# A change to a kernel

A Trainium2 kernel in raw Bass. Each change is traced through the code before it is run; then its result is given, and at the end why.

## The inputs

From the reference program:

~~~python
D_MODEL = 1024
BATCH = 1
SEQ = 1024
DEPTH = 2
GRID_W = 64
CTX_LEN = 256
N_EVEN = (DEPTH + 1) // 2
N_ODD = DEPTH // 2
N_MOD = 6
EPS = 1e-6
POOL_WINDOWS = (2, 4, 8, 16)
N_POOL = 4
POOL_GROUP = 3 * D_MODEL // 16
POOL_WIDTH = N_POOL * POOL_GROUP
FOURIER_WIDTH = D_MODEL // 4
AB_WIDTH = POOL_WIDTH + FOURIER_WIDTH
HEAD_DIM = 64
N_Q_HEADS = D_MODEL // 128
N_KV_HEADS = N_Q_HEADS // 4
GQA_GROUP = N_Q_HEADS // N_KV_HEADS
WINDOW = 128
BLOCK = 128
ROPE_THETA = 10000.0
RWKV_HEADS = D_MODEL // 128
RWKV_WIDTH = RWKV_HEADS * HEAD_DIM
DECAY_LORA = 64
AAA_LORA = 64
GATE_LORA = 128
GN_EPS = 64e-5
ATT_WIDTH = N_Q_HEADS * HEAD_DIM
KV_WIDTH = N_KV_HEADS * HEAD_DIM
CD_SIZES = (ATT_WIDTH, KV_WIDTH, KV_WIDTH, 3 * RWKV_WIDTH, DECAY_LORA, AAA_LORA, GATE_LORA)
CD_WIDTH = 2560
CD_OUT = ATT_WIDTH + RWKV_WIDTH
D_FF = 2816
kernel_name = 'hybrid_pool_fourier_swa_rwkv7_dit'
~~~

The reference program's inputs, by name, type and shape:

~~~text
x: float32 [1, 1024, 1024]
c: float32 [1, 1024]
ctx: float32 [1, 256, 1024]
c_ctx: float32 [1024]
ada_w: float32 [2, 1024, 6144]
ada_b: float32 [2, 6144]
norm1: float32 [2, 1024]
norm2: float32 [2, 1024]
ffn_up: float32 [2, 1024, 5632]
ffn_conv: float32 [2, 3, 5632]
ffn_down: float32 [2, 2816, 1024]
ab_w_in: float32 [1, 1024, 1024]
pool_w: float32 [1, 4, 192, 192]
pool_scale: float32 [1, 768]
fourier_w: float32 [1, 256, 256]
ab_w_out: float32 [1, 1024, 1024]
cd_w_in: float32 [1, 1024, 2560]
q_norm: float32 [1, 64]
k_norm: float32 [1, 64]
attn_sink: float32 [1, 8]
rwkv_conv: float32 [1, 3, 1536]
rwkv_w0: float32 [1, 2, 512]
rwkv_w2: float32 [1, 2, 64, 512]
rwkv_a0: float32 [1, 2, 512]
rwkv_a2: float32 [1, 2, 64, 512]
rwkv_k_k: float32 [1, 512]
rwkv_k_a: float32 [1, 512]
rwkv_r_k: float32 [1, 8, 64]
rwkv_lnx_w: float32 [1, 512]
rwkv_lnx_b: float32 [1, 512]
rwkv_g_up: float32 [1, 128, 512]
cd_w_out: float32 [1, 1024, 1024]
~~~

## The kernel

This version passes the check below. Parts that the changes do not touch are left out, as marked.

~~~python
import numpy as np
import concourse.bass as bass
from concourse import mybir
ALU = mybir.AluOpType
ACT = mybir.ActivationFunctionType
AX = mybir.AxisListType
F32 = mybir.dt.float32
F32R = mybir.dt.float32r
P = 128
D = 1024
KT = D // P
SEQ = 1024
# ... lines 13 to 33 left out
class Kernel:
    def __init__(self, nc, a, out):
# ... lines 36 to 38 left out
        self.sems = []
# ... lines 40 to 58 left out
        self.eye = place("eye", [P, P], F32)
        self.eye2 = place("eye2", [P, P // 2], F32)
# ... lines 61 to 65 left out
        self.ps = nc.psum_tensor("ps", [P, 2, 4, 512], F32).__enter__()
# ... lines 67 to 72 left out
    def sem(self, name):
        sem = self.nc.alloc_semaphore(name)
        self.sems.append(sem)
        return sem
    def phase_over(self):
        self.nc.clear_and_free_semaphores(self.sems)
        self.nc.all_engine_barrier(sem_only=True)
        self.sems = []
# ... lines 81 to 92 left out
class Weights:
    def __init__(self, K, name, dram, nblk):
        self.K, self.dram, self.nblk = K, dram, nblk
# ... lines 96 to 107 left out
    def divide_one(self, pool, raw, slot, nth, turn, to=None):
        K = self.K
        hi, lo = to or (K.whi[:, slot, :], K.wlo[:, slot, :])
        pool.wait_ge(self.loaded[raw], 16 * (turn + 1))
# ... lines 112 to 116 left out
    mm = None
# ... lines 118 to 123 left out
def bank_cols(K, slot, cols=COLS):
# ... lines 125 to 132 left out
        mm = pe.matmul(bank[32 * j:32 * j + 32, :], K.cond[:, k, :], piece[:, i * 512:(i + 1) * 512],
                       start=k == 0, stop=k == KT - 1)
# ... lines 135 to 137 left out
        mm = pe.transpose(bank[:, b * P:(b + 1) * P], row[:, b * P:(b + 1) * P], K.eye[:, :])
# ... lines 139 to 146 left out
def gains_of(dve, K, n, conds=(0, 1)):
# ... lines 148 to 158 left out
        self.K, self.n = K, n
# ... lines 160 to 168 left out
    def bank(self, c):
        return self.K.ps[:, c % 2, 3, :]
# ... lines 171 to 176 left out
        return sum(1 for i in range(8 * c + k) if i % 8 in self.POOL_KS)
# ... lines 178 to 180 left out
        K = self.K
# ... lines 182 to 263 left out
        mm = pe.matmul(K.ps[:, slot, c, 0:width], wt[:, s, w], x[:, k, at:at + width],
                       start=start and n == 0, stop=stop and n == 2)
    return mm
class TokenNorm(NormStream):
    def __init__(self, K, n, n_chunks, added, t_at=None):
        self.K, self.n, self.added = K, n, added
# ... lines 270 to 319 left out
def start_phase(K):
    nc, a = K.nc, K.a
    K.za = K.place("za", [P, 6, PW], F32, at=K.s_at)
    K.zb = K.place("zb", [P, 2, NT], F32, at=K.s_at + 4 * 6 * PW)
# ... lines 324 to 328 left out
    K.dft_g = K.place("dft_g", [P, 2, 512], F32, at=K.ring_at + 8320)
# ... lines 330 to 341 left out
    rows_done, row_out, turned, mod_done, gains = [K.sem(f"ada_{x}") for x in (
# ... lines 343 to 351 left out
    with nc.Block() as block:
# ... lines 353 to 380 left out
        def _(pool):
# ... lines 382 to 385 left out
            pool.memset(K.eye[:, :], 0.0).then_inc(eye0, 1)
# ... lines 387 to 402 left out
        def _(act):
# ... lines 404 to 414 left out
            act.copy(row[:, :], K.ps[:, 0, 0, :]).then_inc(row_out, 1)
# ... lines 416 to 421 left out
            def evict(m):
                act.wait_ge(done, m + 1)
                z = bank_cols(K, m % 2)
                if m < 6:
                    act.copy(K.za[:, m, ZA_AT[0]:ZA_AT[0] + SEQ], z[:, 0:SEQ])
                    act.copy(K.za[:, m, ZA_AT[1]:ZA_AT[1] + CTX], z[:, SEQ:NT]).then_inc(stored, 1)
                else:
                    act.copy(K.zb[:, m - 6, :], z).then_inc(stored, 1)
            act.wait_ge(zeroed, 3)
            for m in range(KT):
                if m == 2:
                    for half in range(2):
                        act.wait_ge(g_done, half + 1)
                        act.copy(K.dft_g[:, half, :], K.ps[:, 1, 3, :]).then_inc(g_out, 1)
                evict(m)
                if m == 3:
                    act.wait_ge(piece_used, 16)
                    act.copy(row2[:, :], K.ps[:, 0, 3, :]).then_inc(row_out, 1)
                if m == 6:
                    act.wait_ge(piece_used, 32)
                    act.copy(row2[:, :], K.ps[:, 0, 3, :]).then_inc(row_out, 1)
        @block.tensor
        def _(pe):
# ... lines 445 to 455 left out
            ada_turn(pe, K, K.ps[:, 0, 1, :], row).then_inc(turned, 1)
# ... lines 457 to 483 left out
            for m in range(2, KT):
                pe.wait_ge(W.split, m + 1)
                pe.wait_ge(stored, m - 1)
                for k in range(KT):
# ... lines 488 to 495 left out
                    if m in (4, 7) and k == 5:
# ... lines 497 to 501 left out
                        ada_turn(pe, K, K.ps[:, 1, 3, :], row2).then_inc(turned, 1)
# ... lines 503 to 506 left out
        def _(dve):
# ... lines 508 to 511 left out
            dve.wait_ge(turned, 1)
# ... lines 513 to 531 left out
            dve.tensor_tensor(K.eye2[:, :], K.eye[:, 0:64], K.eye[:, 64:128], ALU.add).then_inc(gains, 1)
# ... lines 533 to 549 left out
            def quad_mods(quad):
                dve.wait_ge(turned, quad + 1)
# ... lines 552 to 566 left out
class OutProduct:
    def __init__(self, K, tag, dram, layer, n_chunks, y_dram):
        self.K, self.dram, self.layer, self.y_dram = K, dram, layer, y_dram
# ... lines 570 to 583 left out
        K = self.K
# ... lines 585 to 591 left out
        K = self.K
# ... lines 593 to 608 left out
        K = self.K
# ... lines 610 to 617 left out
    def round_y(self, act, c, k):
# ... lines 619 to 622 left out
        act.copy(self.K.uhi[:, k, x], self.y[k][:, x]).then_inc(self.y_hi, 1)
    def split_y(self, dve, c, k):
        K = self.K
# ... lines 626 to 630 left out
        K = self.K
# ... lines 632 to 652 left out
        K, norm = self.K, self.norm
# ... lines 654 to 702 left out
class InProduct:
    STEPS = {(1, 5): [0], (1, 6): [1], (1, 7): [2], (2, 0): [3], (2, 2): [4], (2, 4): [5], (2, 6): [6], (2, 7): [7]}
    def __init__(self, K, end_added):
        self.K = K
# ... lines 707 to 740 left out
        K, W, norm = self.K, self.W, self.norm
# ... lines 742 to 764 left out
    def act(self, act):
        K, norm, st, rc = self.K, self.norm, self.st, self.K.S("rconv")
# ... lines 767 to 778 left out
        for m in range(ZT + 1):
# ... lines 780 to 792 left out
            elif m == 18:
                act.activation(st[0:64, m % 3, :], z[0:64, :], ACT.Tanh)
                act.copy(st[64:128, m % 3, :], z[64:128, :]).then_inc(self.ready, 1)
            elif m == 19:
                act.activation(o, z, ACT.Sigmoid).then_inc(self.ready, 1)
            else:
                act.copy(o, z).then_inc(self.ready, 1)
# ... lines 800 to 812 left out
        K, norm, st, rc = self.K, self.norm, self.st, self.K.S("rconv")
# ... lines 814 to 827 left out
        self.K = K
# ... lines 829 to 852 left out
        K = self.K
# ... lines 854 to 861 left out
def ffn_phase(K, tag, dram, layer, cols, segs, y_dram=None, out=None):
# ... lines 863 to 905 left out
    with nc.Block() as block:
# ... lines 907 to 920 left out
        def _(pool):
            all_ks = [(c, k) for c in range(len(cols)) for k in norm.POOL_KS]
            def up(g, par):
# ... lines 924 to 929 left out
                for q in range(4):
# ... lines 931 to 938 left out
                    turn = (2 * g if is_early(g) else 3 * g - 1) + q // 2
# ... lines 940 to 1124 left out
def pool_fourier_phase(K):
    nc, a = K.nc, K.a
    za, zb = K.za, K.zb
    HALF = SEQ // 2
# ... lines 1129 to 1149 left out
    with nc.Block() as block:
# ... lines 1151 to 1228 left out
        def _(act):
            for t in range(NPQ):
                act.wait_ge(pq_done, t + 1)
                n = 256 if t == FT4 else 512
                act.copy(PQ[:, t, 0:n], K.ps[:, 1, t % 3, 0:n]).then_inc(pq_out, 1)
            for n, m in enumerate(order):
# ... lines 1235 to 1240 left out
                if m >= 6:
                    act.copy(even[:, m - 6, :], K.ps[:, 0, 2 * (m - 6), :])
                    act.copy(yt[:, HALF:HALF + 1], K.ps[:, 1, m - 6, CTX:CTX + 1])
                    act.copy(yt[:, SEQ:NT], K.ps[:, 1, m - 6, 0:CTX]).then_inc(y_out, 1)
# ... lines 1245 to 1264 left out
def attention_phase(K):
# ... lines 1266 to 1306 left out
    eye = K.place("att_eye", [P, P], F32R, at=K.ring_at + 13824)
# ... lines 1308 to 1311 left out
    S = lambda n: K.sem("att_" + n)
# ... lines 1313 to 1316 left out
    fac_done, normed, turned, cos_done, sin_done, roped = [
        S(x) for x in ("factor", "normed", "turned", "cos", "sin", "roped")]
# ... lines 1319 to 1321 left out
        S(x) for x in ("scored", "maxed", "topped", "exp", "ds", "es", "den", "rden")]
    p_turned, p_act, p_dve, pv_done, rs_done, y_done = [
        S(x) for x in ("p_turned", "p_act", "p_dve", "pv", "rs", "y")]
# ... lines 1325 to 1330 left out
    bank = lambda n: K.ps[:, n // 4, n % 4, :]
# ... lines 1332 to 1376 left out
    with nc.Block() as block:
# ... lines 1378 to 1406 left out
        def _(pool):
# ... lines 1408 to 1419 left out
            def low_of(c, blocks):
# ... lines 1421 to 1425 left out
                for hh in range(1 if c in (3, Q10B) else 2):
                    pool.wait_ge(q_hi, 2 * q_seq(c) + hh + 1)
                    src, dst = slice(64 * hh, 64 * hh + 64), slice(64 - 64 * hh, 128 - 64 * hh)
# ... lines 1429 to 1461 left out
        def _(pe):
# ... lines 1463 to 1477 left out
            def turn(c):
                g, x, col, w = chunk(c)
                if x == 2:
                    pe.wait_ge(normed, k_seq(c) + 1)
                else:
                    pe.wait_ge(q_in[x], 16 * (g + 1))
                pe.matmul(turn_ps(c), rot if x == 2 else rotq[:, :], X[:, x_at(x, col):x_at(x, col) + w],
                          start=True, stop=True).then_inc(turned, 1)
# ... lines 1486 to 1628 left out
        def _(act):
# ... lines 1630 to 1643 left out
            def high(c):
# ... lines 1645 to 1650 left out
                if x == 2:
                    act.copy(khi[:, g, col:col + w], X[:, r]).then_inc(k_hi, 1)
# ... lines 1653 to 1655 left out
                for hh in range(2):
                    q = slice(64 * hh, 64 * hh + 64)
                    act.copy(qs[q, 2 * x + hh, col:col + w], X[q, r]).then_inc(q_hi, 1)
# ... lines 1659 to 1675 left out
            def p_copy(b, j):
# ... lines 1677 to 1682 left out
                act.copy(pT[:, t % RING, :, :].rearrange("p h c -> p (h c)"), pt_ps(t)).then_inc(p_act, 1)
            def spread_out(b):
# ... lines 1685 to 1687 left out
                act.copy(rs[:, :], rs_ps).then_inc(rs_done, 1)
# ... lines 1689 to 1734 left out
        def _(dve):
# ... lines 1736 to 1740 left out
            def rope(c):
# ... lines 1742 to 1744 left out
                dve.wait_ge(turned, n + 1)
# ... lines 1746 to 1752 left out
            def low_of(c):
# ... lines 1754 to 1760 left out
                for hh in ((1,) if c in (3, Q10B) else (0, 1)):
                    dve.wait_ge(q_hi, 2 * q_seq(c) + hh + 1)
                    src, dst = slice(64 * hh, 64 * hh + 64), slice(64 - 64 * hh, 128 - 64 * hh)
                    dve.tensor_tensor(qs[dst, 2 * x + hh, col:col + w], X[src, r], qs[src, 2 * x + hh, col:col + w],
# ... lines 1765 to 1810 left out
            dve.tensor_copy(eye[:, :], K.eye[:, :]).then_inc(consts, 1)
# ... lines 1812 to 1849 left out
CL = 64
NC = NT // CL
NL = SEQ // CL
# ... lines 1853 to 1855 left out
TILES = PAIRS * TOK
RGROUPS = TILES // 2
LV = 5
NS = 3
GAP = 5
STAGES = 5 + 2 * LV
GN_EPS = 64e-5
class Rwkv:
    def __init__(self, K):
        self.K = K
        self.at, self.low = K.u_at, K.w_at
        keep, low = self.keep, self.low_keep
        self.AZ = K.place("rw_az", [P, NS, 4, P], F32, at=K.ring_at)
        self.PX = K.place("rw_px", [P, NS, 4, CL], F32, at=K.ring_at + 6144)
        self.M = K.place("rw_m", [P, NS, 4, CL], F32, at=K.ring_at + 12288)
        self.TS = low("ts", [P, NS, 22, CL])
        self.XX = low("x", [P, NS, 2, 4, CL])
        self.TW = low("tw", [P, NS, 4, P])
        self.XT0 = keep("xt0", [P, NS, 4, CL])
        self.ar = keep("ar", [P, 3, 2, 2, 2, P])
        self.beta = keep("beta", [P, 3, 2, 256])
        self.kappa = keep("kappa", [P, 3, 2, 256])
        self.v = keep("v", [P, 3, 256])
        self.G = keep("G", [P, 2, NC, CL])
        self.HP = keep("HP", [P, 2, NC, CL])
# ... lines 1881 to 1885 left out
        self.S = keep("S", [P, 2, 2, CL])
# ... lines 1887 to 1903 left out
        self.mask = keep("mask", [P, 3, 2, CL])
        self.level = keep("level", [P, 2 + 2 * LV, CL])
# ... lines 1906 to 1919 left out
        return t
    def low_keep(self, name, shape):
        t = self.K.place("rw_" + name, shape, F32, at=self.low)
        self.low += -(-4 * int(np.prod(shape[1:])) // 32) * 32
        assert self.low <= self.K.u_at, name
        return t
def rwkv_phase(K):
    nc, a = K.nc, K.a
    R = Rwkv(K)
# ... lines 1929 to 1936 stand in the diff
    v_in = sems("v_in", 3)
    stored = sems("stored", 2)
    (const_in, tail_in, eyes, one_set, halves, b1_ready, b1_read, b2_ready, b2_read, s_init, sg_done, kk2_done,
     c_done, cx_done, e_done, pend_done, x_done, km_done, inv_done, akk_done, scaled, sum_done, bp_done,
     be_done, squared, inv_v_done, shifted, moved, move_out, read, read_out, fin, y_early_in) = [K.sem("rw_" + n) for n in (
         "const_in", "tail_in", "eyes", "one_set", "halves", "b1_ready", "b1_read", "b2_ready", "b2_read",
         "s_init", "sg_done", "kk2_done", "c_done", "cx_done", "e_done", "pend_done", "x_done", "km_done",
         "inv_done", "akk_done", "scaled", "sum_done", "bp_done", "be_done", "squared", "inv_v_done", "shifted",
         "moved", "move_out", "read", "read_out", "fin", "y_early_in")]
    both = [(c, hp) for hp in range(2) for c in range(2)]
    HALF = [slice(0, 64), slice(64, 128)]
# ... lines 1948 to 1957 left out
    def latents_upto(g):
        return sum(latent_group(x) for x in range(g + 1))
# ... lines 1960 to 1962 left out
    FIRST, DRAIN, LAST = -2 * GAP, 5 * TILES + 10, 5 * TILES + 33
    def tile_at(k, age):
        i = k // GAP - age
        return (i, k % GAP + GAP * age) if 0 <= i < TILES else None
    def follow(k):
        i, e = (k - 16) // GAP, (k - 16) % GAP
        return (i // TOK, 2 * (i % TOK) + e // 2) if k >= 16 and i < TILES and e in (0, 2) else None
    def trail(k):
# ... lines 1971 to 1973 left out
        i, e = (k - 1) // GAP - TOK, (k - 1) % GAP
# ... lines 1975 to 1997 left out
        return tail_at(k, 0) is not None or tail_at(k, 2) is not None
    def scans(k):
        return [] if k >= DRAIN else [(which, p, n) for which, x in ((0, follow(k)), (1, trail(k))) if x is not None
                for p, n in [x] if n >= 1]
    def last_steps(k):
        n = k - DRAIN
        return ([(0, NC - 2 + n)] if n < 2 else []) + ([(1, 4 + n)] if 4 + n < NC else [])
    LAST_STEPS = [x for k in range(DRAIN, LAST) for x in last_steps(k)]
# ... lines 2006 to 2017 stand in the diff
    def uses_b2(k):
        g, r = prep(k)
        return g is not None and (r in LORA or r == SUMS or r == GATE and latent_group(g)) or tail_at(k, 1) is not None
    def direction(which, p):
        return p % 2 if which == 0 else 1 - p % 2
# ... lines 2023 to 2039 stand in the diff
    def spread_read(g):
        return b1_after(slot_of(g, SPREAD))
    def sums_read(g):
        return b2_after(slot_of(g, SUMS))
    def bonus_read(g):
        return b1_after(slot_of(g, BONUS))
    def gate_read(g):
        while not latent_group(g):
# ... lines 2048 to 2060 left out
    def at(kind, h, d):
        return kind + 2 * d + h
# ... lines 2063 to 2068 left out
    STARTS = {x: n + 1 for n, x in enumerate(sorted([(w, p) for w in range(2) for p in range(PAIRS)],
                                                    key=lambda x: start_slot(*x)))}
    def bank(s, b):
        return K.ps[:, s // 2, 2 * (s % 2) + b, :]
    def banks(s):
        return K.ps[:, s // 2, 2 * (s % 2):2 * (s % 2) + 2, :]
    B1, B2 = K.ps[:, 1, 2, :], K.ps[:, 1, 3, :]
    def units(ap):
        return ap.rearrange("p (h d) c -> p h d c", h=2)
    def over_heads(m):
        return m.rearrange("p (o d) c -> p o d c", o=1).to_broadcast([P, 2, 2, CL])
    def both_ways(x):
        return x.rearrange("p (o c) -> p o c", o=1).to_broadcast([P, 2, 256])
    def y_turns(s, turn):
        return sum(latent(token_tile(i)) for i in range(s, s + NS * turn, NS))
    SIDE = [slice(0, 64), slice(64, 128)]
    with nc.Block() as engines:
        @engines.sync
        def _(sp):
# ... lines 2088 to 2108 left out
            for g in range(RGROUPS):
                if g + 2 < RGROUPS:
                    sp.wait_ge(be_done, g + 1)
                    sp.wait_ge(bp_done, latents_upto(g))
                    if g:
                        sp.wait_ge(b2_read, gate_read(g))
                    load(g + 2)
                if g + 3 < RGROUPS:
                    i = 2 * g + 1
                    sp.wait_ge(turned[i % NS], i // NS + 1)
# ... lines 2119 to 2129 left out
            while done < 4 * PAIRS:
                p, j = done // 4, done % 4 + 1
                if done == 4 * PAIRS - 4:
                    i = TILES - 1
                    sp.wait_ge(o_out[i % NS], i // NS + 1)
                    sp.wait_ge(o_done[(i - 1) % NS], (i - 1) // NS + 1)
# ... lines 2136 to 2145 left out
        def _(pool):
# ... lines 2147 to 2154 left out
            pool.memset(R.one[:, 0, 0::CL], 0.0).then_inc(one_set, 1)
            pool.memset(R.one[:, 1, CL - 1::CL], 0.0).then_inc(one_set, 1)
# ... lines 2157 to 2160 left out
            for k in range(FIRST, LAST):
                g, r = prep(k)
                if g is not None and r == SUMS:
                    pool.wait_ge(b2_read, sums_read(g))
                    pool.tensor_tensor(R.inv[:, :], R.ss[:, :], R.expo[:, :], ALU.pow).then_inc(inv_done, 1)
                t = tail_at(k, 1)
                if t is not None:
                    n = tails_before(*t)
                    pool.wait_ge(b2_read, var_read(n))
                    pool.tensor_tensor(R.inv_v[:, :], R.sv[:, :], R.expo[:, :], ALU.pow).then_inc(inv_v_done, 1)
        @engines.tensor
        def _(pe):
            def spread(inv):
                for tl in range(2):
                    for h in range(2):
                        mm = pe.matmul(B1[HALF[h], 256 + tl * P:256 + (tl + 1) * P],
                                       inv[:, 2 * tl + h:2 * tl + h + 1].to_broadcast([P, 64]), K.eye[:, :],
# ... lines 2178 to 2183 left out
            def background(k):
                g, r = prep(k)
                if uses_b1(k):
                    pe.wait_ge(b1_read, B1_USED[k])
                    if lora_before(k) is not None:
                        pe.wait_ge(b2_read, b2_after(lora_before(k)))
                    for which, p, n in scans(k):
# ... lines 2191 to 2195 left out
                        pe.wait_ge(o_out[i % NS], i // NS + 1)
# ... lines 2197 to 2200 left out
                        if latent(t):
                            for q in SIDE:
                                mm = pe.matmul(B1[q, 128 + which * 64:192 + which * 64], R.S[q, which, n % 2, :],
                                               R.Q[q, d, c * CL:(c + 1) * CL], start=True, stop=True)
# ... lines 2205 to 2221 left out
            def last_scans(k):
                if k == DRAIN:
                    pe.wait_ge(b1_read, B1_USED[DRAIN])
                    for i in range(TILES - NS, TILES):
                        pe.wait_ge(o_out[i % NS], i // NS + 1)
                        pe.wait_ge(y_out[i % NS], y_turns(i % NS, i // NS + 1))
                for which, n in last_steps(k):
# ... lines 2229 to 2235 left out
                            mm = pe.matmul(bank(2 - 2 * which, n % 2)[q, 0:64], R.G[q, d, c, :], R.S[q, which, n % 2, :],
                                           start=True, stop=True)
                        mm.then_inc(moved, 1)
                    if (which, n - 1 - which) in LAST_STEPS:
                        pe.wait_ge(read_out, LAST_STEPS.index((which, n - 1 - which)) + 1)
                    for q in SIDE:
                        mm = pe.matmul(bank(1, n % 2)[q, 0:64] if which else bank(2, 1)[q, 0:64], R.S[q, which, n % 2, :],
                                       R.Q[q, d, c * CL:(c + 1) * CL], start=True, stop=True)
                    mm.then_inc(read, 1)
# ... lines 2245 to 2251 stand in the diff
                        pe.wait_ge(const_in, 32)
                        pe.wait_ge(b1_read, B1_USED[k])
                        for part, side in ((0, 0), (1, 1), (0, 1), (1, 0)):
                            to = (B2[:, 0:256], B1[:, 256:512])[part]
                            mm = pe.matmul(to[SIDE[side], :], R.mats[SIDE[part], g // 5, way, 64 * side:64 * side + 64],
                                           R.wal[SIDE[part], g % 2, :], start=True, stop=True)
                    if g is not None and r == SUMS:
                        pe.wait_ge(kk2_done, g + 1)
                        pe.wait_ge(one_set, 8)
                        for tl in range(2):
                            mm = pe.matmul(B2[:, 2 * tl:2 * tl + 2], R.kk2[:, tl * P:(tl + 1) * P], R.heads[:, :],
                                           start=True, stop=True)
                    t = tail_at(k, 1)
                    if t is not None:
                        pe.wait_ge(squared, tails_before(*t) + 1)
                        for tl in range(2):
                            mm = pe.matmul(B2[:, 8 + 2 * tl:10 + 2 * tl], R.sq[:, tl * P:(tl + 1) * P], R.heads[:, :],
                                           start=True, stop=True)
                    if g is not None and r == GATE and latent_group(g):
                        n = sum(1 for x in range(g % 2, g + 1, 2) if latent_group(x))
                        pe.wait_ge(gl_in[g % 2], 16 * n)
                        mm = pe.matmul(B2[:, 0:256], R.mats[:, g // 5, 2, :], R.gl[:, g % 2, :], start=True, stop=True)
                    mm.then_inc(b2_ready, 1)
            def tile_step(k, age):
                i, n = tile_at(k, age)
                s, turn, t = i % NS, i // NS, token_tile(i)
                g, tl = i // 2, t % 2
                b0, b1 = bank(s, 0), bank(s, 1)
                ar = R.ar[:, g % 3, tl]
                def toks(c):
                    return slice(tl * P + 64 * c, tl * P + 64 * c + 64)
                if n == 0:
                    if turn:
                        pe.wait_ge(o_out[s], turn)
                        pe.wait_ge(y_out[s], y_turns(s, turn))
# ... lines 2287 to 2300 stand in the diff
                        for d in range(2):
                            halves_of = ar[:, d, :, :].rearrange("p m (c x) -> p (m c) x", c=2)
                            for c, hp in both:
                                to = bank(s, hp)[HALF[c], kind * 256:(kind + 1) * 256].rearrange("p (m d x) -> p d m x", m=2, d=2)
                                mm = pe.matmul(to[:, d], src[HALF[hp], g % 3, d, toks(c)],
                                               halves_of[HALF[hp], c ^ d:3 + c:2 + c - (c ^ d), :], start=True, stop=True)
                    mm.then_inc(pairs[s], 1)
                elif n == 2:
                    pe.wait_ge(masked[s], turn + 1)
                    pe.wait_ge(xt0_out[s], turn + 1)
                    for d in range(2):
# ... lines 2312 to 2322 stand in the diff
                        pe.wait_ge(z_out[s], turn + 1)
                    for h in range(2):
                        for c in range(2):
                            for d in range(2):
                                xt = XX[HALF[c], s, side(j - 1, h, d), h, :] if j else XT0[HALF[c], s, 2 * h + d, :]
# ... lines 2328 to 2343 stand in the diff
                        return q, XX[HALF[q], s, side(j - 1, h, d) if j else h, 2 + c, :], PX[HALF[q], s, 2 * c + h, :]
                    for h, d in HD:
                        for c in range(2):
                            q, x, px = operands(h, d, c)
                            to = c ^ d if j == LV - 1 else c
                            mm = pe.matmul(bank(s, q)[HALF[to], P + h * CL:P + (h + 1) * CL], x, px,
                                           start=True, stop=True)
                    if j < LV - 1:
                        for c in range(2):
                            for h, d in HD:
                                q, x, px = operands(h, d, c)
                                to = side(j + 1, h, d)
                                mm = pe.matmul(bank(s, q)[HALF[to], 256 + c * CL:256 + (c + 1) * CL], px, x,
                                               start=True, stop=True)
                    mm.then_inc(sq_done[s], 1)
                    if n == ZSTEP:
                        for h, d in HD:
                            for c in range(2):
                                mm = pe.matmul(bank(s, c)[HALF[c ^ d], 384 + h * CL:384 + (h + 1) * CL],
                                               TS[HALF[c], s, at(KA, h, d), :], TS[HALF[c], s, VALUE + h, :],
                                               start=True, stop=True)
                        mm.then_inc(z_done[s], 1)
                elif n == 3 + 2 * LV:
                    pe.wait_ge(xt_out[s], LV * (turn + 1))
                    for h, d in HD:
                        for c in range(2):
                            mm = pe.matmul(bank(s, d)[HALF[c], h * P:(h + 1) * P], XX[HALF[c ^ d], s, d, h, :],
                                           AZ[HALF[c ^ d], s, 2 * h + d, :], start=True, stop=True)
                    mm.then_inc(w_done[s], 1)
                else:
                    pe.wait_ge(w_out[s], turn + 1)
                    for d in range(2):
                        for c, hp in both:
                            gq = bank(s, c)[HALF[hp], d * P:(d + 1) * P]
                            to, x = (gq, BR + 1) if latent(t) else (gq[:, 0:CL], 1)
                            to = to.rearrange("p (k c) -> p k c", c=CL)
                            mm = pe.matmul(to, TW[HALF[c], s, 2 * d + hp, 0:64],
                                           TS[HALF[c], s, at(BETA, hp, d):at(BETA, hp, d) + x:BR, :], start=True, stop=True)
                        for c, hp in both:
                            pe.matmul(bank(s, c)[HALF[hp], 256 + d * CL:256 + (d + 1) * CL], TS[HALF[c], s, at(KAPPA, hp, d), :],
                                      TS[HALF[c], s, VALUE + hp, :], start=True, stop=False)
                        for c, hp in both:
                            mm = pe.matmul(bank(s, c)[HALF[hp], 256 + d * CL:256 + (d + 1) * CL],
                                           TS[HALF[c], s, at(BETA, hp, d), :], TW[HALF[c], s, 2 * d + hp, 64:128],
                                           start=False, stop=True)
                    if latent(t):
                        for d in range(2):
                            for c, hp in both:
                                pe.matmul(bank(s, c)[HALF[hp], 384:448], TS[HALF[c], s, VALUE + hp, :],
                                          TS[HALF[c], s, at(KR, hp, d), :], start=d == 0, stop=False)
                            for c, hp in both:
                                mm = pe.matmul(bank(s, c)[HALF[hp], 384:448], TW[HALF[c], s, 2 * d + hp, 64:128],
                                               TS[HALF[c], s, at(BR, hp, d), :], start=False, stop=d == 1)
                    mm.then_inc(o_done[s], 1)
            for k in range(FIRST, DRAIN):
                for what in PE_ORDER[k % 10]:
                    if what in AGES:
                        if tile_at(k, AGES.index(what)) is not None:
                            tile_step(k, AGES.index(what))
                    elif what == "b":
# ... lines 2404 to 2411 left out
        def _(act):
# ... lines 2413 to 2424 left out
            def lora(k):
                g, r = prep(k)
                if g is not None and r in LORA:
# ... lines 2428 to 2433 left out
                    act.wait_ge(b2_ready, b2_after(k))
                    act.activation(R.sg[:, way, :], B2[:, 0:256], ACT.Tanh, bias=R.der[:, p, way:way + 1], scale=0.5)
                    act.activation(R.ta[:, way, :], B1[:, 256:512], ACT.Tanh, bias=R.der[:, p, 2 + way:3 + way],
                                   scale=0.5).then_inc(b2_read, 1)
                    act.wait_ge(b2_read, b2_after(k))
                    act.activation(R.sg[:, way, :], R.sg[:, way, :], ACT.Copy, bias=0.5, scale=0.5).then_inc(sg_done, 1)
            def sums(k):
                g, r = prep(k)
                t = tail_at(k, 1)
                if g is not None and r == SUMS or t is not None:
                    act.wait_ge(b2_ready, b2_after(k))
                    if t is not None:
# ... lines 2446 to 2449 left out
                        ins = act.activation(R.sv[:, :], B2[:, 8:12], ACT.Identity, bias=R.geps[:, 0:1], scale=1.0 / 64)
                    if g is not None and r == SUMS:
                        ins = act.activation(R.ss[:, :], B2[:, 0:4], ACT.Identity, bias=K.epsc[:, 0:1])
                    ins.then_inc(b2_read, 1)
# ... lines 2454 to 2462 left out
            def decays(k):
                g, r = prep(k)
                if g is not None and r == 4:
                    p = g // 5
                    at = group_cols(g) // CL
# ... lines 2468 to 2470 left out
                    act.activation(R.pend[:, p % 2, 0, at:at + 4], R.c[:, 0, CL - 1::CL], ACT.Exp, scale=-DECAY)
                    act.activation(R.pend[:, p % 2, 1, at:at + 4], R.c[:, 1, 0::CL], ACT.Exp,
# ... lines 2473 to 2475 left out
            def gates(k):
                g, r = prep(k)
                if g is not None and r == GATE and latent_group(g):
                    at = group_cols(g)
                    act.wait_ge(b2_ready, b2_after(k))
# ... lines 2481 to 2483 left out
                    act.copy(R.gate[:, p % 2, at:at + 256], B2[:, 0:256]).then_inc(b2_read, 1)
            def centred(k):
                t = tail_at(k, 0)
                if t is not None:
                    n = tails_before(*t)
                    act.wait_ge(b1_read, centre_read(n))
                    act.activation(R.sq[:, :], R.yc[:, n % 2, :], ACT.Square).then_inc(squared, 1)
            def tile_step(k, age):
                i, n = tile_at(k, age)
                s, turn, t = i % NS, i // NS, token_tile(i)
# ... lines 2494 to 2507 stand in the diff
                    if n == ZSTEP:
                        act.wait_ge(z_done[s], turn + 1)
                    w = 2 if j == LV - 1 else 4
                    act.copy(XX[:, s, :, 0:w, :].rearrange("p b u c -> p b (u c)"),
                             banks(s)[:, :, P:P + w * CL]).then_inc(xt_out[s], 1)
                    if n == ZSTEP:
                        for q in range(2):
                            z = banks(s)[HALF[q], ::-1 if q else 1, 384:512]
                            ins = act.copy(AZ[HALF[q], s, :, 64:128].rearrange("p (h d) c -> p d h c", d=2),
                                           z.rearrange("p d (h c) -> p d h c", h=2))
                        ins.then_inc(z_out[s], 1)
                elif n == 3 + 2 * LV:
                    act.wait_ge(w_done[s], turn + 1)
                    act.copy(TW[:, s].rearrange("p (b i) c -> p b (i c)", b=2), banks(s)[:, :, 0:256]).then_inc(w_out[s], 1)
                elif n == 4 + 2 * LV and latent(t):
                    act.wait_ge(o_out[s], turn + 1)
# ... lines 2524 to 2528 left out
                    act.copy(R.Y[:, t * P:(t + 1) * P].rearrange("p (c x) -> p c x", c=2),
                             banks(s)[:, :, 384:448]).then_inc(y_out[s], 1)
            for k in range(FIRST, DRAIN):
                for what in ACT_ORDER[k % 10]:
                    if what in AGES:
                        if tile_at(k, AGES.index(what)) is not None:
                            tile_step(k, AGES.index(what))
                    elif what == "q":
                        squares(k)
                    elif what == "l":
                        lora(k)
                    elif what == "s":
                        sums(k)
                    elif what == "k":
                        keys(k)
                    elif what == "d":
                        decays(k)
                    elif what == "g":
# ... lines 2547 to 2553 left out
        def _(dve):
            eye = K.eye2[:, :].rearrange("p (o c) -> p o c", o=1).to_broadcast([P, NS * 4, CL])
            for x in (M, XT0):
                ins = dve.tensor_copy(x[:, :, :, :].rearrange("p s u c -> p (s u) c"), eye)
            ins.then_inc(eyes, 1)
            def background(k):
                g, r = prep(k)
                for which, x in ((0, follow(k)), (1, trail(k))):
                    if x is not None and x[1] == 0:
                        d = direction(which, x[0])
                        i = TOK * x[0] + ORDER[x[0] % 2].index(ORDER[d][0])
                        dve.wait_ge(o_out[i % NS], i // NS + 1)
# ... lines 2566 to 2571 left out
                for which, p, n in scans(k):
# ... lines 2573 to 2575 left out
                    if n < NC - 1:
                        dve.wait_ge(o_out[i % NS], i // NS + 1)
                        ins = dve.scalar_tensor_tensor(R.S[:, which, (n + 1) % 2, :], B1[:, which * 64:which * 64 + 64],
                                                 R.pend[:, p % 2, d, c:c + 1], R.HP[:, d, c, :], ALU.mult, ALU.add)
                for which, p, n in scans(k):
# ... lines 2581 to 2583 left out
                    if latent(t):
                        dve.wait_ge(y_out[i % NS], y_turns(i % NS, i // NS + 1))
                        y = R.Y[:, c * CL:(c + 1) * CL]
# ... lines 2587 to 2611 left out
            def last_scans(k):
                for which, n in last_steps(k):
# ... lines 2614 to 2624 left out
                    y = R.Y[:, c * CL:(c + 1) * CL]
                    dve.tensor_tensor(y, y, bank(1, n % 2)[:, 0:64] if which else bank(2, 1)[:, 0:64],
                                      ALU.add).then_inc(read_out, 1)
            def finish(k):
# ... lines 2629 to 2638 left out
                dve.wait_ge(b2_read, gate_read(5 * p + t[1]))
                dve.tensor_tensor(z, z, R.gate[:, p % 2, at:at + 256], ALU.mult).then_inc(fin, 1)
            def prepare(k):
# ... lines 2642 to 2665 left out
                if r == 5:
                    dve.wait_ge(e_done, 3 * g + 1)
                    if g >= 3:
                        i = 2 * (g - 3) + 1
                        for x in (i - 1, i):
                            dve.wait_ge(o_out[x % NS], x // NS + 1)
                    chunks = lambda x: x.rearrange("p t (c x) -> p t c x", c=2)
                    pairs_of = lambda x: x.rearrange("p (t c x) -> p t c x", t=2, c=2)
                    for d in range(2):
                        ins = dve.tensor_tensor(chunks(R.ar[:, g % 3, :, d, 0, :])[:, :, ::-1 if d else 1, :],
# ... lines 2676 to 2679 left out
                    dve.tensor_tensor(R.kappa[:, g % 3], R.km[:, :, :], R.c[:, :, :], ALU.mult).then_inc(scaled, 1)
                if r == 6:
                    dve.wait_ge(r_in[b], 16 * (g // 2 + 1))
                    dve.tensor_tensor(R.ar[:, g % 3, :, :, 1, :], tiles(R.e1[:, :, :]), tiles(both_ways(R.r_in[:, b, :])),
# ... lines 2684 to 2690 left out
                if r == 7:
                    dve.wait_ge(akk_done, g + 1)
                    dve.scalar_tensor_tensor(R.beta[:, g % 3], R.ta[:, :, :], -0.5, R.c[:, :, :], ALU.mult,
                                             ALU.mult).then_inc(be_done, 1)
            def tile_step(k, age):
                i, n = tile_at(k, age)
                s, turn, t = i % NS, i // NS, token_tile(i)
                b0, b1 = bank(s, 0), bank(s, 1)
                if n == 1:
                    dve.wait_ge(pairs[s], turn + 1)
                    dve.wait_ge(tail_in, 32)
                    dve.tensor_tensor(TS[:, s, BR:BR + 12, :].rearrange("p (q h) c -> p h q c", h=2),
                                      banks(s)[:, :, 128:512].rearrange("p h (q c) -> p h q c", c=CL),
                                      R.mask[:, :, :, :].rearrange("p (o k) d c -> p o (k d) c", o=1)
                                      .to_broadcast([P, 2, 6, CL]), ALU.mult).then_inc(masked[s], 1)
                    dve.copy_predicated(units(XT0[:, s]), over_heads(R.level[:, 0:2, :]).bitcast(mybir.dt.uint32),
                                        banks(s)[:, :, 0:128].rearrange("p h (d c) -> p h d c", d=2)
                                        ).then_inc(xt0_out[s], 1)
                elif n == 2:
                    dve.wait_ge(crossed[s], turn + 1)
                    dve.copy_predicated(units(M[:, s]), over_heads(R.mask[:, 1, ::-1, :]).bitcast(mybir.dt.uint32),
                                        banks(s)[:, :, 0:P].rearrange("p h (d c) -> p h d c", d=2)).then_inc(m_out[s], 1)
                elif 3 <= n < 3 + 2 * LV and n % 2 == 1:
                    j = (n - 3) // 2
                    dve.wait_ge(p_done[s], LV * turn + j + 1)
                    dve.tensor_tensor(PX[:, s].rearrange("p (b h) c -> p b h c", b=2),
                                      banks(s)[:, :, 0:128].rearrange("p b (h c) -> p b h c", h=2),
                                      R.level[:, 2 + 2 * j:4 + 2 * j, :].rearrange("p (o h) c -> p o h c", o=1)
                                      .to_broadcast([P, 2, 2, CL]), ALU.mult).then_inc(p_out[s], 1)
                elif n == 4 + 2 * LV:
                    c0, p, g = 2 * t, i // TOK, i // 2
                    gq = banks(s)[:, :, 0:256].rearrange("p c (d x) -> p d c x", d=2)
                    hp = banks(s)[:, :, 256:384].rearrange("p c (d x) -> p d c x", d=2)
                    dve.wait_ge(o_done[s], turn + 1)
                    dve.wait_ge(pend_done, g + 1)
                    dve.tensor_tensor(R.G[:, :, c0:c0 + 2, :], gq[:, :, :, 0:64],
                                      K.eye2[:, :].rearrange("p (o q c) -> p o q c", o=1, q=1)
                                      .to_broadcast([P, 2, 2, 64]), ALU.add)
                    ins = dve.tensor_tensor(R.HP[:, :, c0:c0 + 2, :], hp,
                                            R.pend[:, p % 2, :, c0:c0 + 2].rearrange("p d (c o) -> p d c o", o=1)
                                            .to_broadcast([P, 2, 2, 64]), ALU.mult)
                    if latent(t):
                        ins = dve.tensor_tensor(
                            R.Q[:, :, t * P:(t + 1) * P].rearrange("p d (c x) -> p d c x", c=2),
                            gq[:, :, :, 64:128],
                            R.ar[:, g % 3, t % 2, :, 1, :].rearrange("p d (c x) -> p d c x", c=2), ALU.add)
# ... lines 2737 to 2762 left out
def build(nc, a, out):
    K = Kernel(nc, a, out)
    K.z = nc.dram_tensor("z_scratch", (ZT, P, NT), F32, kind="Internal").ap()
    K.y = nc.dram_tensor("y_scratch", (KT, P, SEQ), F32, kind="Internal").ap()
# ... lines 2767 to 2772 left out
    for f in phases[:STOP]:
        f()
        if K.sems:
# ... lines 2776 to 2848 left out
def _constants(arr, f):
# ... lines 2850 to 2867 left out
    src, dst = (np.arange(P) % CL)[:, None], np.arange(CL)[None, :]
# ... lines 2869 to 2871 left out
        before = src < dst if way == 0 else src > dst
# ... lines 2873 to 2905 left out
~~~

## The check

Each version is built for the chip and then run in the instruction-level simulator with its race detector on. The run must end, and the outputs must be finite and agree with the reference within bounds. A version can fail by a data race, a semaphore race, a deadlock, NaN or inf, wrong values, a read of memory that it has not written, or a refusal by the build. The simulator fills memory that was never written with NaN and refuses most reads of bytes that still belong to an earlier tile. The race detector takes semaphore waits and drains, with what follows from them, as order. Queue order serves between TensorE's matmuls and transposes, except in the row-tile case below; on another engine it does not order a compute instruction's write after an earlier compute instruction's read, whatever the distance. It also counts as data races, when nothing orders them, two engines on one PSUM bank and 32-partition quadrant, reads included; two matmuls from different row tiles of one tiling mode into one bank and quadrant; and two Pool instructions in which different Q7 cores both read or both write the same 16 partitions, the cores being counted from each operand's start partition. A wait on an engine's compute instruction covers its earlier compute instructions. Most reads of SBUF or PSUM bytes last written under another tensor's name are refused, padding included.

## Change 1, to the kernel above

~~~diff
--- before.py
+++ after.py
@@ -1929,8 +1929,8 @@
     TS, AZ, M, PX, TW, XT0, XX = R.TS, R.AZ, R.M, R.PX, R.TW, R.XT0, R.XX
     def sems(name, n=NS):
         return [K.sem(f"rw_{name}{s}") for s in range(n)]
-    turned, tm_out, pairs, masked, xt0_out, crossed, m_out = [sems(n) for n in (
-        "turned", "tm_out", "pairs", "masked", "xt0_out", "crossed", "m_out")]
+    turned, tm_out, pairs, masked, xt0_out, crossed, m_out, x0_out = [sems(n) for n in (
+        "turned", "tm_out", "pairs", "masked", "xt0_out", "crossed", "m_out", "x0_out")]
     p_done, p_out, sq_done, xt_out, z_done, z_out, w_done, w_out, o_done, o_out, y_out = [sems(n) for n in (
         "p_done", "p_out", "sq_done", "xt_out", "z_done", "z_out", "w_done", "w_out", "o_done", "o_out", "y_out")]
     kwa_in, r_in, gl_in = [sems(n, 2) for n in ("kwa_in", "r_in", "gl_in")]
@@ -2006,12 +2006,6 @@
     LAST_MOVES = [x for x in LAST_STEPS if x[1] < NC - 1]
     def uses_b1(k):
         return bool(b1_job(k) or [x for x in scans(k) if x[2] < NC - 1 or latent(ORDER[direction(x[0], x[1])][x[2] // 2])])
-    def turn_at(k):
-        for age in range(NS):
-            x = tile_at(k, age)
-            if x is not None and x[1] == 3:
-                return x
-        return None
     def side(j, h, d):
         return d ^ h if j % 2 else d
     ZSTEP = 8
@@ -2023,17 +2017,13 @@
     B1_USED, B2_USED = {}, {}
     for k in range(FIRST, LAST):
         B1_USED[k] = sum(uses_b1(x) for x in range(FIRST, k))
-        B2_USED[k] = sum(uses_b2(x) + (turn_at(x) is not None) for x in range(FIRST, k))
+        B2_USED[k] = sum(uses_b2(x) for x in range(FIRST, k))
     def start_slot(which, p):
         return (50 * p + 16, 0) if which == 0 else (50 * (p + 1) + 1, 1)
     def b1_after(k):
         return B1_USED[k] + 1
-    def b2_rows(k):
-        return B2_USED[k] + (turn_at(k) is not None)
     def b2_after(k):
-        return b2_rows(k) + uses_b2(k)
-    def x_read(i):
-        return B2_USED[GAP * i + 3] + 1
+        return B2_USED[k] + uses_b2(k)
     def lora_before(k):
         slots = [slot_of(g, r) for g in range(RGROUPS) for r in LORA]
         return max([x for x in slots if x < k], default=None)
@@ -2245,7 +2235,7 @@
             def rows(k):
                 g, r = prep(k)
                 if uses_b2(k):
-                    pe.wait_ge(b2_read, b2_rows(k))
+                    pe.wait_ge(b2_read, B2_USED[k])
                     if g is not None and r in LORA:
                         way = LORA.index(r)
                         pe.wait_ge(kwa_in[g % 2], 32 * (g // 2 + 1))
@@ -2287,14 +2277,16 @@
                     pe.wait_ge(be_done, g + 1)
                     pe.wait_ge(v_in[g % 3], 16 * (g // 3 + 1))
                     pe.wait_ge(eyes, 1)
-                    flat = banks(s).rearrange("p b c -> p (b c)")
+                    def turn(x, src):
+                        for c, hp in both:
+                            mm = pe.matmul(bank(s, hp)[HALF[c], x * CL:(x + 1) * CL], src(hp, c), K.eye2[HALF[hp], :],
+                                           start=True, stop=True)
+                        return mm
                     for d in range(2):
-                        pe.transpose(flat[:, d * P:(d + 1) * P], ar[:, d, 0, :], K.eye[:, :])
-                        for kind, src in enumerate((R.beta, R.kappa)):
-                            pe.transpose(flat[:, 256 * (1 + kind) + d * P:256 * (1 + kind) + (d + 1) * P],
-                                         src[:, g % 3, d, tl * P:(tl + 1) * P], K.eye[:, :])
-                    mm = pe.transpose(flat[:, 768:896], R.v[:, g % 3, tl * P:(tl + 1) * P], K.eye[:, :])
-                    mm.then_inc(turned[s], 1)
+                        turn(d, lambda hp, c: ar[HALF[hp], d, 0, HALF[c]])
+                        turn(2 + d, lambda hp, c: R.beta[HALF[hp], g % 3, d, toks(c)])
+                        turn(4 + d, lambda hp, c: R.kappa[HALF[hp], g % 3, d, toks(c)])
+                    turn(6, lambda hp, c: R.v[HALF[hp], g % 3, toks(c)]).then_inc(turned[s], 1)
                 elif n == 1:
                     pe.wait_ge(tm_out[s], turn + 1)
                     for kind, src in enumerate((R.beta, R.kappa)):
@@ -2312,11 +2304,16 @@
                         for c, hp in both:
                             mm = pe.matmul(bank(s, hp)[HALF[c], d * CL:(d + 1) * CL], ar[HALF[hp], d, 0, HALF[c ^ d]],
                                            R.beta[HALF[hp], g % 3, d, toks(c)], start=True, stop=True)
+                    for h in range(2):
+                        for c, d in both:
+                            mm = pe.matmul(bank(s, c)[HALF[d], 256 + h * CL:256 + (h + 1) * CL],
+                                           XT0[HALF[c], s, 2 * h + d, :], K.eye2[HALF[c], :], start=True, stop=True)
                     mm.then_inc(crossed[s], 1)
                 elif n < 3 + 2 * LV and n % 2 == 1:
                     j = (n - 3) // 2
                     if j == 0:
                         pe.wait_ge(m_out[s], turn + 1)
+                        pe.wait_ge(x0_out[s], turn + 1)
                     else:
                         pe.wait_ge(xt_out[s], LV * turn + j)
                     if n == ZSTEP + 1:
@@ -2328,16 +2325,8 @@
                                 mm = pe.matmul(bank(s, c)[HALF[side(j, h, d)], h * CL:(h + 1) * CL],
                                                M[HALF[c], s, 2 * h + d, :], xt, start=True, stop=True)
                     mm.then_inc(p_done[s], 1)
-                    if j == 0:
-                        pe.wait_ge(b2_read, B2_USED[k])
-                        for h in range(2):
-                            mm = pe.transpose(B2[:, 256 + h * P:256 + (h + 1) * P],
-                                              XT0[:, s, 2 * h:2 * h + 2, :].rearrange("p d c -> p (d c)"), K.eye[:, :])
-                        mm.then_inc(b2_ready, 1)
                 elif n < 3 + 2 * LV:
                     j = (n - 4) // 2
-                    if j == 0:
-                        pe.wait_ge(b2_read, x_read(i))
                     pe.wait_ge(p_out[s], LV * turn + j + 1)
                     def operands(h, d, c):
                         q = side(j, h, d)
@@ -2494,14 +2483,14 @@
                 b0, b1 = bank(s, 0), bank(s, 1)
                 if n == 0:
                     act.wait_ge(turned[s], turn + 1)
-                    act.copy(AZ[:, s, :, 0:64].rearrange("p (h d) c -> p d h c", d=2),
-                             b0[:, 0:256].rearrange("p (d h c) -> p d h c", d=2, h=2))
-                    act.copy(TS[:, s, 0:10, :].rearrange("p k c -> p (k c)"),
-                             banks(s).rearrange("p b c -> p (b c)")[:, 256:896]).then_inc(tm_out[s], 1)
-                elif n == 3:
-                    act.wait_ge(b2_ready, B2_USED[k] + 1)
-                    act.copy(XX[:, s, :, 2:4, :].rearrange("p h c x -> p h (c x)"),
-                             B2[:, 256:512].rearrange("p (h c) -> p h c", h=2)).then_inc(b2_read, 1)
+                    act.copy(AZ[:, s, :, 0:64].rearrange("p (h d) c -> p h d c", d=2),
+                             banks(s)[:, :, 0:128].rearrange("p h (d c) -> p h d c", d=2))
+                    act.copy(TS[:, s, 0:10, :].rearrange("p (k h) c -> p h k c", h=2),
+                             banks(s)[:, :, 128:448].rearrange("p h (k c) -> p h k c", c=CL)).then_inc(tm_out[s], 1)
+                elif n == 2:
+                    act.wait_ge(crossed[s], turn + 1)
+                    act.copy(XX[:, s, :, 2:4, :].rearrange("p h c x -> p c h x"),
+                             banks(s)[:, :, 256:384].rearrange("p c (h x) -> p c h x", h=2)).then_inc(x0_out[s], 1)
                 elif 3 < n < 3 + 2 * LV and n % 2 == 0:
                     j = (n - 4) // 2
                     act.wait_ge(sq_done[s], LV * turn + j + 1)
~~~

### Trace

1. Hunks in order.
- H1: adds three semaphores `x0_out[0..2]`.
- H2: removes `turn_at`.
- H3: `B2_USED` drops the `turn_at` term. `b2_rows` and `x_read` go. `b2_after(k)` becomes `B2_USED[k] + uses_b2(k)`.
- H4: `rows` waits on `b2_read >= B2_USED[k]`.
- H5: PE `tile_step`, n == 0. Seven transposes are replaced by `def turn(x, src)`, with matmuls against `K.eye2` into `bank(s, hp)[HALF[c], x*64:(x+1)*64]`, x = 0..6. The last one increments `turned[s]`.
- H6: PE n == 2. Eight more matmuls, `XT0` against `eye2`, into `bank(s, c)[HALF[d], 256:384]`, placed before `crossed[s]`.
- H7: PE n == 3 waits on `x0_out[s]`.
- H8: removes the `XT0` transposes into B2, their `b2_read` wait and `b2_ready` increment, and the `x_read` wait at n == 4.
- H9: ACT n == 0 reads a new layout into `AZ` and `TS`. The B2 copy at n == 3 becomes a copy at n == 2 from `banks(s)[:, :, 256:384]` into `XX`, after `crossed[s]`, incrementing `x0_out[s]`.

2. H1: three more semaphores against the 256 on the core, of which some are reserved, with `phase_over` freeing them between phases. The growth is small and the limit is not near.

3. H2 to H4, B2 counts. The removed code held one `b2_ready` increment (PE) and one `b2_read` increment (ACT) per tile, and both leave with the `turn_at` term. What remains is one `b2_ready` per `uses_b2` slot from `rows`, and one `b2_read` from `lora`, `sums` or `gates`. For the first using slot `B2_USED` = 0 and `b2_after` = 1; for the next, 1 and 2. `sums_read` goes through `b2_after`, so it follows. The counts agree.

4. H5, the name `turn`. `tile_step` sets `s, turn, t = i % NS, i // NS, token_tile(i)`. In the n == 0 branch the uses `if turn:`, `pe.wait_ge(o_out[s], turn)` and `y_turns(s, turn)` come first. Then `def turn(x, src)` rebinds the local name. Is the integer needed afterwards? The rest of the branch only calls `turn(...)` and increments `turned[s]`. The other `elif` branches run in separate calls, where `turn` is the integer again. The code after the chain ends at `mm.then_inc(o_done[s], 1)`, inside `else`. The shadowing does no harm. The lambdas are called at once, so `d` has its current value.

5. H5, values. With `both` = (0,0), (1,0), (0,1), (1,1), the output `bank(s, hp)[HALF[c]]` is `src(hp, c).T @ eye2[HALF[hp]]`. `eye2 = eye[:, 0:64] + eye[:, 64:128]`, so each half is a 64×64 identity. Element [token of chunk c, channel of head hp] lands in bank hp. The old transpose put the same element at partition 64c + token, column 64hp + channel. All operands are F32 in SBUF, both inputs start on the same partition, and the widest column is 7·64 = 448 ≤ 512. `eyes` is incremented by DVE copies that read `eye2`, and PE keeps `wait_ge(eyes, 1)`.

6. H5, row tiles. The row tile is `HALF[hp]` and the bank is hp, so each bank receives one row tile only. Later 64-row matmuls at n == 1 also go from row tile hp to bank hp, behind `tm_out`. Earlier users of the banks are behind `o_out` and `y_out`. There is no clash of row tiles here.

7. H9, n == 0 layout. `AZ` unit 2h+d takes bank h, columns 64d: x = d, which is `ar`. `TS` index 2k+h takes bank h, columns 128+64k. So k = 0,1 is beta d (index 2d+h), k = 2,3 is kappa (4+2d+h), and k = 4 is v (8+h). The old flat order from column 256 was beta (d, h), kappa (d, h), v (h), the same indices. Columns 128:448 are all written by x = 2..6.

8. H6, values and tiles. In `for c, d in both` the output is `bank(s, c)[HALF[d], 256+64h:]` = `XT0[HALF[c], s, 2h+d].T`. ACT writes `XX[p, s, h, 2+c, x]` from bank c, column 256+64h+x, partition 64d+j. The old transpose gave `B2[64d+j, 256+128h+64c+x]` = `XT0[64c+x, 2h+d, j]`, which is the same value. Row tile c goes to bank c, and the preceding matmuls go from row tile hp to bank hp, so these are consistent. Columns 256:384 were read by DVE at n == 1, and PE waits `masked[s]` and `xt0_out[s]` first. `XT0` is written under `xt0_out`. Each group has `start=True, stop=True`, so nothing accumulates.

9. H9, n == 2, the two readers. ACT runs `act.wait_ge(crossed[s], turn + 1)` and then copies `banks(s)[:, :, 256:384]`, all 128 partitions of both banks. DVE at n == 2 runs `dve.wait_ge(crossed[s], turn + 1)` and then `copy_predicated` from `banks(s)[:, :, 0:P]`, the same two banks and all four quadrants. For tile i = 0 (s = 0, turn = 0, slot k = 2) both are released when `crossed[0]` reaches 1, on `K.ps[:, 0, 0:2, :]`. Does anything order them? ACT does not wait on `m_out[s]`, and DVE's branch does not wait on `x0_out[s]`. The only waiter on `x0_out` is PE at n == 3, which is after both.

10. Could an indirect chain order them? A chain from the DVE read to the ACT read would need a wait, standing in ACT's queue ahead of this copy in slot k, on something DVE issues at or after `m_out`, or on another engine's work issued after that engine has waited for it. Such a wait could come from another tile's step or a background job, in either direction. `ACT_ORDER` and the DVE order are left out. At k = 2 only tile 0 exists, since ages 1 and 2 give i < 0, so no other tile step supplies a chain. Only the `prep` jobs could, and the printed lines show none that covers every slot with n == 2. The passing code serialises such pairs on purpose: at the last step ACT waits `o_out[s]` before reading 384:448. The Trainium skill, page "PSUM — Partial Sum Buffer", states that a ScalarE read and a VectorE read on one bank and quadrant collide even on disjoint columns. The check counts this as a data race.

11. Waits removed with H8. `x_read` ordered PE's read of `XX[..., 2:4]` at n == 4, and the earlier `x0_out` wait at n == 3 now covers it. The same wait, with `m_out`, orders PE's n == 3 writes after both readers. The ACT write to `XX` follows the previous turn's PE reads through `crossed`, a later PE increment, which covers the earlier PE instructions. The ACT copies into `XX` of the previous turn precede it through `xt_out` and PE.

12. Deadlock check: `x0_out[s]` gets one increment per turn (1 at i = 0, 2 at i = 3), matching `turn + 1`. ACT's wait on `crossed` at slot k depends on PE's step of the same slot. A cycle through this wait on `crossed` is possible only if PE, ahead of that step, waits, directly or through other engines' work, on ACT work ordered after this copy. The orders are left out. The printed PE waits refer to earlier slots or to DVE and Pool work.

13. Weighing. The counts, layouts and row tiles close. The open fault is the pair of unordered ACT and DVE reads of `banks(s)` after `crossed[s]`, first met at tile 0 and repeated on every tile. A deadlock through the unseen orders is only possible. The forecast is a data race, reported as a PSUM bank conflict.

Verdict before the run: it fails with a data race (chance of passing: 7 in 100).

### Result

The version failed with a data race.

~~~text
PsumBankConflict: PSUM bank conflict (core 0): Activation READ(ps) and the earlier DVE READ(ps) both use PSUM bank 0, partitions 0-31, and nothing orders them: the earlier instruction is DVE instruction #1115 and engine Activation is only synchronized with DVE instructions through #1113.
Prior Instruction I-25000 : DVE CopyPredicated wait:S[rw_crossed0]>=1 out=[dt.float32@rw_m_11239_set:[[768, 128], [1, 256]]] in=[dt.uint32@rw_mask_11273_set+192:[[384, 128], [0, 2], [-64, 2], [1, 64]], dt.float32@ps_set:[[4096, 128], [512, 2], [1, 128]]]  update:S[rw_m_out0]++1
Current Instruction I-23304 : ACT TensorCopy wait:S[rw_crossed0]>=1 out=[dt.float32@rw_x_11241_set+128:[[1536, 128], [64, 2], [256, 2], [1, 64]]] in=[dt.float32@ps_set+256:[[4096, 128], [512, 2], [1, 128]]]  update:S[rw_x0_out0]++1
~~~

## Trying a fix

Step 9 found this fault: DVE #1115 is the `copy_predicated` that increments `rw_m_out0`, the Activation instruction the `rw_x0_out0` copy, both released by `rw_crossed0` alone. ACT must wait for `m_out[s]`, which DVE raises after its read and which implies `crossed[s]`.

~~~diff
--- before.py
+++ after.py
@@ -2489,5 +2489,5 @@
                              banks(s)[:, :, 128:448].rearrange("p h (k c) -> p h k c", c=CL)).then_inc(tm_out[s], 1)
                 elif n == 2:
-                    act.wait_ge(crossed[s], turn + 1)
+                    act.wait_ge(m_out[s], turn + 1)
                     act.copy(XX[:, s, :, 2:4, :].rearrange("p h c x -> p c h x"),
                              banks(s)[:, :, 256:384].rearrange("p c (h x) -> p c h x", h=2)).then_inc(x0_out[s], 1)
~~~

The ACT copy now starts after DVE's read of both banks, and through DVE's own wait after the matmuls. PE at n == 3 still waits for both readers, and the next increment of `m_out[s]` follows that wait, so the count is safe. The new risk is a deadlock: DVE, ahead of its n == 2 step, may wait for an ACT job queued behind this copy. The orders are left out, but the awaited ACT results likely come from earlier slots. Chance of passing: 77 in 100.

The patched version passed the check.

The run confirms that the patched version ends, without a race or a deadlock in the simulator; the patched version was not run on a chip. The patch cures the fault and keeps the whole change. It gives up the overlap of the two reads. The opposite order, DVE waiting on `x0_out[s]`, was not tried. The forecast's remark on earlier slots was a guess at left-out orders.

## Why change 1 failed

The check counts two engines on one bank and quadrant, reads included; the Trainium skill, "PSUM — Partial Sum Buffer", says the same even of disjoint columns. Before the change ACT read B2 at n == 3, so DVE was the only printed reader of `banks(s)` at n == 2. By that page, such reads that overlap in time on a chip raise an error, the run ends with status 1004, and the colliding readers mostly get wrong data (not run).

The trace in hindsight. Steps 9 and 10 decided it and hold. Step 10 rested partly on the left-out orders; the message settles that no chain from them covers this read. Step 12 rested on the same orders. The patched version keeps the copy in place behind the later `m_out[s]` and runs to the end, which settles the deadlock doubt for that form. It leaves the counts, layouts and row tiles of steps 3 to 8 unchanged. Of the waits in step 11 it changes only ACT's on `crossed[s]`, now reached through `m_out[s]`. The simulator accepts them in that form. The last sentence of step 12 leaves out PE's printed waits on loads, such as `kwa_in`, `v_in` and `gl_in`. The message reports the pair at tile 0 alone, so step 13's "repeated on every tile" is not shown.

To carry over. When a change moves a matmul result into a PSUM bank that another engine already reads at the same step, list every TensorE, ScalarE and VectorE access to that bank. Two accesses by different engines that share a 32-partition quadrant of that bank need an order, by semaphore waits or drains with what follows from them, even where both are reads and their columns are disjoint.
